# A change to a kernel

A Trainium2 kernel in Tile. Each change is traced through the code before it is run; then its result is given, and at the end why.

## The inputs

From the reference program:

~~~python
D_MODEL = 1024
BATCH = 1
SEQ = 512
DEPTH = 1
D_RNN = D_MODEL
RNN_HEADS = 8
RNN_HEAD_DIM = D_RNN // RNN_HEADS
RNN_CONV_WIDTH = 4
RGLRU_C = 8.0
D_CONV = D_MODEL
CONF_KERNEL = 31
D_FF = ((8 * D_MODEL // 3 + 127) // 128) * 128
N_BRANCH = 2
N_SUBLAYER = 3
FFN_RES_WEIGHT = 0.5
DEEPNORM_ALPHA = (2.0 * DEPTH) ** 0.25
DEEPNORM_BETA = (8.0 * DEPTH) ** -0.25
LN_EPS = 1e-5
IN_SPLITS = (D_RNN, 2 * D_RNN, 2 * D_RNN + 2 * D_CONV, 2 * D_RNN + 2 * D_CONV + D_MODEL)
D_IN = 2 * D_RNN + 2 * D_CONV + N_BRANCH * D_MODEL
_first_inputs = first_inputs
_narrow_inputs = first_inputs
CHUNK = 64
RMS_EPS = 1e-6
N_BRANCHES = 3
GLA_HEADS = 4
GLA_DK = 128
GLA_DV = 128
GLA_GATE_RANK = 16
GLA_GATE_NORM = 16.0
GLA_KEY_W = GLA_HEADS * GLA_DK
GLA_VAL_W = GLA_HEADS * GLA_DV
ATT_HEADS = 8
ATT_HD = 64
ATT_W = ATT_HEADS * ATT_HD
ATT_LEFT_CHUNKS = 8
REL_MAX = 256
REL_SIZE = REL_MAX + CHUNK
GDN_HEADS = 4
GDN_DK = 128
GDN_DV = 128
GDN_KEY_W = GDN_HEADS * GDN_DK
CONV_W = 4
def setup_inputs(seed=0):
    out = dict(first_inputs(seed))
    for name, value in second_inputs(seed + 1).items():
        if name != "x":
            out[name + "_2"] = value
    for name, value in third_inputs(seed + 2).items():
        if name != "x":
            out[name + "_3"] = value
    return out
def setup_inputs(seed=0):
    import zlib
    import numpy as np
    out = dict(_drawn_inputs(seed))
    spreads = {}
    factors = {}
    for name, (base, spread) in spreads.items():
        noise = np.random.default_rng([zlib.crc32(name.encode()), seed]).standard_normal(out[name].shape)
        drawn = base * np.exp(spread * noise) if base else spread * noise
        out[name] = __import__('jax').numpy.asarray(drawn.astype(out[name].dtype))
    for name, factor in factors.items():
        out[name] = (out[name] * factor).astype(out[name].dtype)
    return out
~~~

## The kernel

This version passes the check below. Parts that the changes do not touch are left out, as marked.

~~~python
import bisect
import heapq
from contextlib import ExitStack
import numpy as np
import concourse.bass as bass
from concourse import bacc as _bacc
from concourse import mybir
from concourse.bass_utils import run_bass_kernel_spmd
from concourse.tile import TileContext
F32 = mybir.dt.float32
F32R = mybir.dt.float32r
U8 = mybir.dt.uint8
AF = mybir.ActivationFunctionType
ALU = mybir.AluOpType
AXX = mybir.AxisListType.X
P = 128
T = 512
D = 1024
KD = D // P
NT = T // P
D_FF = 2816
ALPHA = 2.0 ** 0.25
NSLOT = 68
NF = 6
HG = 4
HT = 5
FULL = slice(0, T)
HALVES = (slice(0, T // 2), slice(T // 2, T))
WOFF = 4000
EOFF = 4500
CLAIM = ("sm", "acc")
SOFF = 2500
def _cols(a):
    return np.ascontiguousarray(np.asarray(a).reshape(-1, P).T)
PV = [
# ... lines 36 to 68 left out
PV_W = [8, 72, 8, 8, 8, 8, 8, 8, 32, 8, 8, 8, 8, 248, 8, 8, 8, 8, 4, 1, 48, 1, 8, 8, 8, 128, 32, 16, 8, 8, 16, 16]
PV_O = {}
_o = 0
for (_n, _), _w in zip(PV, PV_W):
    PV_O[_n] = (_o, _w)
    _o += _w
NPV = _o
CR = [
# ... lines 77 to 82 left out
CR_O = {}
# ... lines 84 to 87 left out
NCR = _o
# ... lines 89 to 103 left out
W_NAMES = [
# ... lines 105 to 110 left out
BLOCKED = {
# ... lines 112 to 117 left out
def blocked(w, cuts):
    keep = np.ones(w.shape[1], bool)
    for c0, n in cuts:
        keep[c0:c0 + n] = False
    w = w[:, keep]
    k, n = w.shape
    return np.ascontiguousarray(w.reshape(k // P, P, n // P, P).transpose(2, 1, 0, 3))
class Weights:
    def __init__(s, ap, cuts):
        s.ap, s.cuts = ap, cuts
    def get(s, r0, nk, c0, n=1):
        c = (c0 - sum(m for a, m in s.cuts if c0 >= a + m)) // P
        if n == 1:
            return s.ap[c, :, r0 // P:r0 // P + nk, :]
        return s.ap[c:c + n, :, r0 // P, :].rearrange("n p m -> p n m")
def prep(inp):
# ... lines 134 to 138 left out
    ga = np.repeat(i["gdn_a_log_2"].reshape(4), 4)
    db = np.tile(i["dt_bias_3"].reshape(32), 4)
    al = np.tile(i["a_log_3"].reshape(32), 4)
# ... lines 142 to 147 left out
    w2 = i["w_in_2"][0]
# ... lines 149 to 158 left out
    out["attb"] = np.ascontiguousarray(np.where(bad[None], np.float32(-1e30), bt))
    ws = i["w_spatial_3"][0]
    out["wsT"] = np.ascontiguousarray(ws.transpose(2, 0, 1))
    out["bsp"] = np.ascontiguousarray(np.broadcast_to(i["b_spatial_3"][0].reshape(1, -1), (P, 8 * P)))
    out["vng"] = np.ascontiguousarray(np.broadcast_to(i["v_norm_g_3"].reshape(1, -1), (P, D)))
    out["vnb"] = np.ascontiguousarray(np.broadcast_to(i["v_norm_b_3"].reshape(1, -1), (P, D)))
    out["cst"], out["m8"], out["rst"] = _consts()
    return out
class VA:
    __slots__ = ("t", "chain", "shape", "reg")
    def __init__(s, t, chain, shape, reg=(0, 1, 2, 3)):
        s.t, s.chain, s.shape, s.reg = t, chain, tuple(shape), reg
    def __getitem__(s, ix):
        full = ix if isinstance(ix, tuple) else (ix,)
        sh = []
        for d, n in enumerate(s.shape):
            if d < len(full):
                if isinstance(full[d], slice):
                    sh.append(len(range(*full[d].indices(n))))
            else:
                sh.append(n)
        reg = s.reg
        if len(reg) == 4 and len(full) > 1 and not s.t.psum:
            if isinstance(full[1], int):
                a, b = full[1], full[1] + 1
            else:
                a, b, _ = full[1].indices(s.shape[1])
            if len(s.shape) == 2 or s.shape[1] == 4:
                n = s.shape[1]
                reg = tuple(range(a * 4 // n, (b * 4 - 1) // n + 1))
        return VA(s.t, s.chain + ((0, ix, None),), sh, reg)
    def rearrange(s, pat, **kw):
        lhs, rhs = [q.split() for q in pat.replace("(", " ( ").replace(")", " ) ").split("->")]
        size, d, grp = dict(kw), 0, None
        for tok in lhs:
            if tok == "(":
                grp = []
            elif tok == ")":
                n = s.shape[d]
                for g in grp:
                    n //= size.get(g, 1)
                for g in grp:
                    size.setdefault(g, n)
                grp, d = None, d + 1
            elif grp is not None:
                grp.append(tok)
            else:
                size[tok] = s.shape[d]
                d += 1
        sh, grp = [], None
        for tok in rhs:
            if tok == "(":
                grp = 1
            elif tok == ")":
                sh.append(grp)
                grp = None
            elif grp is not None:
                grp *= size[tok]
            else:
                sh.append(size[tok])
        return VA(s.t, s.chain + ((1, pat, kw),), sh, s.reg)
    def bitcast(s, dt):
        return VA(s.t, s.chain + ((2, dt, None),), s.shape, s.reg)
    def unsqueeze(s, d):
        return VA(s.t, s.chain + ((3, d, None),), s.shape[:d] + (1,) + s.shape[d:], s.reg)
    def to_broadcast(s, sh):
        return VA(s.t, s.chain + ((4, list(sh), None),), sh, s.reg)
# ... lines 226 to 240 left out
    def cols(s):
        n = 1
        for d in s.shape[1:]:
            n *= d
        return n
class VT:
    __slots__ = ("make", "slot", "real", "writer", "readers", "left", "psum", "dt", "live", "name", "queue")
    def __init__(s, make, slot, psum, dt, name=""):
        s.make, s.slot, s.psum, s.dt, s.name = make, slot, psum, dt, name
        s.real, s.left, s.live = None, 0, False
        s.writer, s.readers = [None] * 4, [[], [], [], []]
        s.queue = []
class Op:
    __slots__ = ("i", "eng", "fn", "a", "kw", "cost", "lat", "prio", "deps", "succ", "wait", "tiles", "start", "func", "t0", "parked", "ins", "outs")
TABLES = [
    ("exp", {AF.Exp, AF.Tanh}),
    ("sigmoid", {AF.Sigmoid, AF.Tanh}),
    ("lnexp", {AF.Ln, AF.Exp}),
    ("sqrt", {AF.Sqrt}),
    ("gelu", {AF.Gelu}),
    ("gelut", {AF.Gelu_apprx_tanh}),
    ("silu", {AF.Silu}),
    ("ars", {AF.Abs_reciprocal_sqrt}),
]
ANYTAB = {AF.Copy, AF.Identity, AF.Square, AF.Relu, AF.Abs}
TEMP = {
    "att_b": 2, "att_p": 2, "att_pt": 5, "gdn_al": 4, "gdn_r": 5, "gdn_sq": 7, "gla_e": 2, "gla_a": 5,
    "junk": 3, "gla_S": 3, "gla_kt": 3, "gla_st": 5, "gla_kh": 5, "rq": 5, "lnq": 5, "lnt": 1, "sg": 4,
    "ada": 7, "ada0": 16, "adaps": 4, "adaacc": 2, "thi": 2, "tlo": 3, "h": 2, "u": 2, "ssd_row": 2, "ssd_e": 2,
    "ssd_er": 2, "ssd_cb": 3, "ssd_bt": 2, "w8": 4, "w0": 6, "w0p": 12,
}
LAT = {("PE", "PE"): 0, ("DVE", "DVE"): 127, ("ACT", "ACT"): 143, ("PE", "DVE"): 200, ("PE", "ACT"): 200,
       ("DVE", "PE"): 260, ("ACT", "PE"): 260}
RESERVE = 7
AHEAD = 7
NEAR = 400
class Rec:
    def __init__(s, k, eng, obj):
        s.k, s.eng, s.obj = k, eng, obj
    def __getattr__(s, name):
        fn = getattr(s.obj, name)
        return lambda *a, **kw: s.k.record(s.eng, name, fn, a, kw)
class Pri:
    def __init__(s, k, off):
        s.k, s.off = k, off
    def __enter__(s):
        s.k.off += s.off
    def __exit__(s, *e):
        s.k.off -= s.off
        return False
class Program:
    def __init__(s):
        s.ops, s.off, s.caps, s.big = [], 0, {}, False
    def record(s, eng, name, fn, a, kw):
        o = Op()
        o.i, o.eng, o.fn, o.a, o.kw = len(s.ops), eng, fn, a, kw
        o.prio = o.i + s.off
        if eng == "PE" and not s.big:
            o.prio -= SOFF
        ins, outs = [], []
        pos = list(a)
        first = kw.get("out", pos[0] if pos else None)
# ... lines 303 to 314 left out
        after, hold = kw.pop("after", None), kw.pop("hold", None)
# ... lines 316 to 344 left out
        o.ins, o.outs = [v.t for v in ins], [v.t for v in outs]
# ... lines 346 to 348 left out
        s.ops.append(o)
    def price(s, o, name, first, ins, outs, pos, kw):
        n = first.cols if isinstance(first, VA) else 0
        if o.eng == "PE":
# ... lines 353 to 403 left out
    def order(s):
# ... lines 405 to 407 left out
        for o in ops:
            o.succ = []
            o.start = None
            o.wait = len(o.deps)
            o.parked = None
            o.t0 = 0.0
# ... lines 414 to 429 left out
        done, table, now = 0, None, 0.0
        out = []
        head = 0
        def lacking(o):
# ... lines 434 to 448 left out
            return None
        def wake(key):
            for e in engs:
                q = parked.get((key, e))
                while q:
                    i = heapq.heappop(q)
                    if ops[i].parked == key:
                        ops[i].parked = None
                        heapq.heappush(ready[e], (ops[i].prio, i))
                        break
        while done < len(ops):
# ... lines 460 to 479 left out
            while again:
                again = False
                for e in engs:
# ... lines 483 to 541 left out
                    for q in o.succ:
# ... lines 543 to 545 left out
                        if so.wait == 0:
                            heapq.heappush(pend, (so.t0, q))
                            heapq.heappush(events, so.t0)
            while events and events[0] <= now:
                heapq.heappop(events)
            if done < len(ops):
                if not events:
                    raise RuntimeError(f"no order found: {len(ops) - done} left, free {free}")
                now = heapq.heappop(events)
        s.time = now
        return out
    def emit(s, order):
        for o in order:
            for t in o.tiles:
                if t.real is None:
                    t.real = t.make()
            a = [v.real() if isinstance(v, VA) else v for v in o.a]
            kw = {q: v.real() if isinstance(v, VA) else v for q, v in o.kw.items()}
            o.fn(*a, **kw)
class K(Program):
    switch = 800
    def __init__(s, nc, tc, I, O, ctx):
        super().__init__()
        s.nc, s.tc, s.I, s.O = nc, tc, I, O
        s.V, s.A, s.E = Rec(s, "DVE", nc.vector), Rec(s, "ACT", nc.scalar), Rec(s, "PE", nc.tensor)
        s.D, s.G = Rec(s, "DMA", nc.sync), Rec(s, "POOL", nc.gpsimd)
        s.cpool = ctx.enter_context(tc.tile_pool(name="const", bufs=1))
        s.sb = ctx.enter_context(tc.tile_pool(name="sb", bufs=1))
        s.pp = ctx.enter_context(tc.tile_pool(name="pp", bufs=1, space=bass.MemoryType.PSUM))
        s.WB, s.WR = 6, 3
        s.nconst = 0
        s.pvt = s.const(NPV)
        s.ident = s.const(P)
        with s.pri(-3 * WOFF):
            s.D.dma_start(s.pvt, I["pv"])
            s.D.dma_start(s.ident, I["cst"][:, 0:P])
        s.U = s.const(P)
        s.D.dma_start(s.U, I["cst"][:, P:2 * P])
        s.ones = s.const(P)
        s.V.memset(s.ones, 1.0)
        s.eps6 = s.const(1)
        s.V.memset(s.eps6, 1e-6)
        s.ones_r = s.const(P, F32R)
        s.A.copy(s.ones_r, s.ones)
        s.eps12 = s.const(1)
        s.V.memset(s.eps12, 1e-12)
        s.eps5 = s.const(1)
        s.V.memset(s.eps5, 1e-5)
    def pri(s, off):
        return Pri(s, off)
    def pv(s, name, j=None):
        o, w = PV_O[name]
        if j is None:
            return s.pvt[:, o:o + w]
        return s.pvt[:, o + j:o + j + 1]
    def parts(s, name, n):
        return [t[:, q * P:(q + 1) * P] for t in (s.c(name) for _ in range(n)) for q in range(4)]
    def const(s, w, dt=F32, parts=P):
        s.nconst += 1
        nm = f"k{s.nconst}"
        return VA(VT(lambda: s.cpool.tile([parts, w], dt, name=nm, tag=nm), None, False, dt), (), (parts, w))
    def tile(s, w, dt, tag, bufs, name):
        s.caps[tag] = bufs
        return VA(VT(lambda: s.sb.tile([P, w], dt, tag=tag, name=name, bufs=bufs), tag, False, dt, name), (), (P, w))
    def c(s, name="c", w=T, dt=F32, tag="c", bufs=NSLOT):
        return s.tile(w, dt, tag, bufs, name)
    def small(s, w, name="small", bufs=8, tag=None):
        return s.tile(w, F32, tag or f"s{w}", bufs, name)
    def dram(s, rows, name, w=T):
        return VA(VT(lambda: s.tc.dram_tile([rows, w], F32, name=name), None, False, F32), (), (rows, w))
    def ps(s, tag="sm", name=None):
        n = {"mm": 4, "sm": 3, "acc": 1}[tag]
        s.caps[tag] = n
        return VA(VT(lambda: s.pp.tile([P, T], F32, tag=tag, name=name or tag, bufs=n), tag, True, F32, name), (), (P, T))
    def finish(s):
        order = s.order()
        with s.tc.manual_schedule():
            s.emit(order)
    def newpair(s):
        return s.c("hi", dt=F32R), s.c("lo", dt=F32R)
    def pair(s, src, out=None, sl=FULL):
        hi, lo = out or s.newpair()
        s.A.copy(hi[:, sl], src)
        s.V.tensor_tensor(lo[:, sl], src, hi.bitcast(F32)[:, sl], ALU.subtract)
        return hi, lo
    def total(s, p, src, split=True):
        if split:
            hi, lo = s.c("thi", dt=F32R)[:, :src.shape[1]], s.c("tlo", dt=F32R)[:, :src.shape[1]]
            s.pair(src, (hi, lo))
            s.E.matmul(p, s.ones_r, hi, start=True, stop=False)
            s.E.matmul(p, s.ones_r, lo, start=False, stop=True)
        else:
            s.E.matmul(p, s.ones, src, start=True, stop=True)
    def pair_scaled(s, src, col):
        hi, lo = s.newpair()
        s.A.activation(hi, src, AF.Copy, scale=col)
        s.V.scalar_tensor_tensor(lo, src, col, hi.bitcast(F32), ALU.mult, ALU.subtract)
        return hi, lo
    def warm(s, func, after):
        s.A.activation(s.small(1, "warm", bufs=2), after[:, 0:1], func)
    def wload(s, src, kk, mw):
        n = kk * mw
        with s.pri(-WOFF):
            raw = s.tile(D, F32, "wraw", s.WR, "wraw")[:, :n]
            hi = s.tile(D, F32R, "whi", s.WB, "whi")[:, :n]
            lo = s.tile(D, F32R, "wlo", s.WB, "wlo")[:, :n]
# ... lines 652 to 658 left out
        return hi.rearrange("p (k m) -> p k m", m=mw), lo.rearrange("p (k m) -> p k m", m=mw)
    def wcols(s, nk, w, c0, mw, row0):
        ws = []
        for k0 in range(0, nk, 8):
            kk = min(8, nk - k0)
            src = w.get(row0 + k0 * P, kk, c0)
            ws.append(s.wload(src, kk, mw))
        return ws
    def gemm(s, xs, w, c0, evac, row0=0):
        s.gemm_w(xs, s.wcols(len(xs), w, c0, P, row0), evac, FULL)
    def gemm_halves(s, xs, specs):
        ws = [s.wcols(len(xs), w, c0, P, row0) for w, c0, evac, row0 in specs]
        for sl in HALVES:
            for (_, _, evac, _), wt in zip(specs, ws):
                s.gemm_w(xs, wt, evac, sl)
    def gemm_w(s, xs, ws, evac, sl):
        nk = len(xs)
        ps = s.ps("mm")[:, :sl.stop - sl.start]
        s.big = True
        for k, (xh, xl) in enumerate(xs):
            wh, wl = ws[k // 8]
            wh, wl = wh[:, k % 8], wl[:, k % 8]
            s.E.matmul(ps, wh, xh[:, sl], start=k == 0, stop=False)
            s.E.matmul(ps, wh, xl[:, sl], start=False, stop=False)
            s.E.matmul(ps, wl, xh[:, sl], start=False, stop=k == nk - 1)
        s.big = False
        with s.pri(-EOFF):
            evac(ps, sl)
    def outer(s, mats):
        tags = ["mm"] * 4 + ["acc", "sm"]
        pss = [s.ps(t, "outer") for t in tags[:sum(n for _, _, n in mats)]]
        got = {}
        def load(q):
            for w, c0, n in mats:
                raw = s.c("w0")[:, :n * P]
                hi, lo = s.c("w0p", dt=F32R)[:, :n * P], s.c("w0p", dt=F32R)[:, :n * P]
                s.D.dma_start(raw.rearrange("p (n m) -> p n m", m=P), w.get(q * P, 1, c0, n))
                s.pair(raw, (hi, lo), slice(0, n * P))
                got.setdefault(q, []).extend((hi[:, j * P:(j + 1) * P], lo[:, j * P:(j + 1) * P]) for j in range(n))
        def mult(q, x):
            s.big = True
            for ps, (wh, wl) in zip(pss, got[q]):
                s.E.matmul(ps, wh, x[0], start=q == 0, stop=False)
                s.E.matmul(ps, wh, x[1], start=False, stop=False)
                s.E.matmul(ps, wl, x[0], start=False, stop=q == KD - 1)
            s.big = False
        return load, mult, pss
    def gemm_f32(s, xs, specs, halves=False):
        ws = []
        for w, c0, _, row0 in specs:
            with s.pri(-WOFF):
                raw = s.tile(D, F32, "wraw", s.WR, "wraw").rearrange("p (k m) -> p k m", m=P)
                s.D.dma_start(raw, w.get(row0, KD, c0))
            ws.append(raw)
        for sl in HALVES if halves else (FULL,):
            for (_, _, evac, _), wt in zip(specs, ws):
                ps = s.ps("mm")[:, :sl.stop - sl.start]
                s.big = True
                for k, x in enumerate(xs):
                    s.E.matmul(ps, wt[:, k], x[:, sl], start=k == 0, stop=k == KD - 1)
                s.big = False
                with s.pri(-EOFF):
                    evac(ps, sl)
    def gemm_tm(s, xs, w, c0, evac):
        nk = len(xs)
        pss = [s.ps("mm") for _ in range(NT)]
        s.big = True
        for k0 in range(0, nk, 2):
            wh, wl = s.wload([w.get((k0 + j) * P, 1, c0, NT) for j in range(2)], 2, T)
            for tb in range(NT):
                sl = slice(tb * P, (tb + 1) * P)
                for k in (k0, k0 + 1):
                    xh, xl = xs[k]
                    s.E.matmul(pss[tb], xh[:, sl], wh[:, k - k0], start=k == 0, stop=False)
                    s.E.matmul(pss[tb], xl[:, sl], wh[:, k - k0], start=False, stop=False)
                    s.E.matmul(pss[tb], xh[:, sl], wl[:, k - k0], start=False, stop=k == nk - 1)
        s.big = False
        with s.pri(-EOFF):
            for tb in range(NT):
                evac(tb, pss[tb])
    def rstd(s, v, scale, eps, tile, tmp, tmp2):
        A, V = s.A, s.V
        A.activation(tile, v, AF.Abs_reciprocal_sqrt, bias=eps[:v.shape[0]], scale=scale)
        V.tensor_scalar(tmp, v, scale, eps[:v.shape[0]], ALU.mult, ALU.add)
        V.tensor_tensor(tmp2, tile, tile, ALU.mult)
        V.scalar_tensor_tensor(tmp2, tmp2, -0.5, tmp, ALU.mult, ALU.mult)
        V.scalar_tensor_tensor(tile, tmp2, 1.5, tile, ALU.add, ALU.mult)
        return tile
    def softplus(s, y, shape_w, name, **kw):
        A, V = s.A, s.V
        w = shape_w
        parts = iter(s.parts("sp", 2) if w == P else [s.small(w, bufs=8) for _ in range(6)])
        e = next(parts)
        A.activation(e, y, AF.Abs)
        A.activation(e, e, AF.Exp, scale=-1.0)
# ... lines 754 to 772 left out
    def __init__(s, k, xs):
        s.k, s.t, s.tmp = k, xs, None
    def add(s, m, sl=FULL):
        k, t = s.k, s.t[m][:, sl]
        if m == 0:
            p = k.ps()
            k.E.matmul(p, k.ones, t, start=True, stop=True)
            piv = k.c("lnpiv")
            k.A.activation(piv, p, AF.Copy, scale=1.0 / P)
            for q in s.t:
                k.V.tensor_tensor(q, q, piv, ALU.subtract)
            s.sq, s.sd = k.c("lnsq"), k.c("lnsd")
            k.A.activation(s.sq, t, AF.Square)
        else:
            q = k.c("lnq")[:, sl]
            k.A.activation(q, t, AF.Square)
            k.V.tensor_tensor(s.sd[:, sl], (s.t[0] if m == 1 else s.sd)[:, sl], t, ALU.add)
            k.V.tensor_tensor(s.sq[:, sl], s.sq[:, sl], q, ALU.add)
    def finish(s, eps, sl=FULL):
        k = s.k
        w = sl.stop - sl.start
        if s.tmp is None:
            s.tmp = [k.c(n) for n in ("lne", "lne2", "lnvar", "lnr", "lnt")]
        e, e2, var, r, t2 = (q[:, sl] for q in s.tmp)
        pd, pq = k.ps()[:, :w], k.ps()[:, :w]
        k.E.matmul(pd, k.ones, s.sd[:, sl], start=True, stop=True)
        k.E.matmul(pq, k.ones, s.sq[:, sl], start=True, stop=True)
        k.A.activation(e2, pd, AF.Square, scale=1.0 / D)
        k.A.activation(e, pd, AF.Copy, scale=1.0 / D)
        k.V.scalar_tensor_tensor(var, pq, 1.0 / D, e2, ALU.mult, ALU.subtract)
        k.rstd(var, 1.0, eps, r, e2, t2)
        for t in s.t:
            k.V.tensor_tensor(t[:, sl], t[:, sl], e, ALU.subtract)
            k.V.tensor_tensor(t[:, sl], t[:, sl], r, ALU.mult)
        return s.t
class LayerNorm2:
    def __init__(s, k):
        s.k, s.t, s.rm = k, [], None
    def add(s, t):
        s.t.append(t)
        if len(s.t) == 2:
            s.run = s.k.c("lnrun")
        if len(s.t) > 1:
            s.k.V.tensor_tensor(s.run, s.t[0] if len(s.t) == 2 else s.run, t, ALU.add)
    def finish(s, eps, sl):
        k = s.k
        if s.rm is None:
            s.e, s.rm = k.c("lne"), RmsSum(k)
        e = s.e[:, sl]
        p = k.ps()[:, :sl.stop - sl.start]
        k.E.matmul(p, k.ones, s.run[:, sl], start=True, stop=True)
        k.A.activation(e, p, AF.Copy, scale=1.0 / D)
        for t in s.t:
            k.V.tensor_tensor(t[:, sl], t[:, sl], e, ALU.subtract)
            s.rm.add(t, sl)
        r = s.rm.finish(D, eps, sl)
        for t in s.t:
            k.V.tensor_tensor(t[:, sl], t[:, sl], r[:, sl], ALU.mult)
        return s.t
class RmsPE:
    def __init__(s, k):
        s.k, s.n = k, 0
    def add(s, t, sl):
        k = s.k
        if s.n == 0:
            s.p, s.sl = k.ps("acc")[:, :sl.stop - sl.start], sl
        q = k.c("rq")[:, sl]
        k.A.activation(q, t[:, sl], AF.Square)
        k.E.matmul(s.p, k.ones, q, start=s.n == 0, stop=s.n == KD - 1)
        s.n += 1
    def finish(s, n, eps):
        k = s.k
        r, a, b = (k.c(m)[:, s.sl] for m in ("rr", "rt", "rt2"))
        return k.rstd(s.p, 1.0 / n, eps, r, a, b)
class RmsSum:
    def __init__(s, k):
        s.k, s.q, s.tmp = k, None, None
    def add(s, t, sl=FULL, col=None):
        k = s.k
        kw = {} if col is None else dict(scale=col)
        if s.q is None:
            s.q = k.c("rmsq")
            s.fresh = {0, 1}
        hs = {0, 1} if sl is FULL else {HALVES.index(sl)}
        if hs <= s.fresh:
            s.fresh -= hs
            k.A.activation(s.q[:, sl], t[:, sl], AF.Square, **kw)
        else:
            q = k.c("rq")[:, sl]
            k.A.activation(q, t[:, sl], AF.Square, **kw)
            k.V.tensor_tensor(s.q[:, sl], s.q[:, sl], q, ALU.add)
    def finish(s, n, eps, sl=FULL, also=None, split=False):
        k = s.k
        if s.tmp is None:
            s.tmp = [k.c(m) for m in ("rr", "rt", "rt2")]
        r, a, b = (q[:, sl] for q in s.tmp)
        p = k.ps()[:, :sl.stop - sl.start]
        if also is None:
            k.total(p, s.q[:, sl], split)
        else:
            k.E.matmul(p, k.ones, s.q[:, sl], start=True, stop=False)
            k.E.matmul(p, also[1], also[0].q[:, sl], start=False, stop=True)
        k.rstd(p, 1.0 / n, eps, r, a, b)
        return s.tmp[0]
def conv_first(k, acc, src, wcol, bcol):
    if bcol is None:
        k.A.activation(acc, src, AF.Copy, scale=wcol)
    else:
        k.A.activation(acc, src, AF.Identity, scale=wcol, bias=bcol)
def conv_taps(k, acc, src, wcols):
    for sh in sorted(wcols):
        k.V.scalar_tensor_tensor(acc[:, sh:], src[:, :T - sh], wcols[sh], acc[:, sh:], ALU.mult, ALU.add)
def swiglu(k, us, wg, g0, wu, u0, wd, down, done=()):
    parts = ((0, 8), (8, 15), (15, 22))
    for pi, (a, b) in enumerate(parts):
        last = pi == len(parts) - 1
        mids, tmp = {}, {}
        def evs(cc):
            def ev_g(ps, sl):
                if cc not in tmp:
                    tmp[cc] = k.c("sg")
                k.A.activation(tmp[cc][:, sl], ps, AF.Silu)
            def ev_u(ps, sl):
                t = tmp[cc][:, sl]
                k.V.tensor_tensor(t, t, ps, ALU.mult)
                mids[cc] = k.pair(t, mids.get(cc), sl)
            return ev_g, ev_u
        specs = []
        for cc in range(a, b):
            eg, eu = evs(cc)
            specs += [(wg, g0 + cc * P, eg, 0), (wu, u0 + cc * P, eu, 0)]
        if pi == 0 and done:
            with k.pri(-EOFF):
                for j in range(len(done) // 2):
                    specs[2 * j][2](done[j], FULL)
                    specs[2 * j + 1][2](done[len(done) // 2 + j], FULL)
            specs = specs[len(done):]
        elif pi == 0:
            k.gemm_halves(us, specs[:HG])
            specs = specs[HG:]
        for w, c0, ev, r0 in specs:
            k.gemm(us, w, c0, ev)
        ms = [mids[cc] for cc in range(a, b)]
        def evd(m):
            return lambda ps, sl: down(last, m, ps, sl)
        for m in range(KD - HT if last else KD):
            k.gemm(ms, wd, m * P, evd(m), row0=a * P)
        if last:
            k.gemm_halves(ms, [(wd, m * P, evd(m), a * P) for m in range(KD - HT, KD)])
def block1(k):
    nc, I, A, V, E = k.nc, k.I, k.A, k.V, k.E
    csil = k.const(KD)
    A.activation(csil, k.pv("c"), AF.Silu)
    modc = k.const(72)
    cbc = [k.c("cbc") for _ in range(2)]
    def cb(q):
        return cbc[q // 4][:, (q % 4) * P:(q % 4 + 1) * P]
    def ada(j, on_pe, n=4):
        w = n * P
        tmp = k.c("adaps")
# ... lines 933 to 935 left out
        for q in range(KD):
            if q * w % T == 0:
                t = k.c("ada0" if j < 2 * KD else "ada").rearrange("p (k m) -> p k m", m=w)
                src = I["ada_w"][q * P:(q + T // w) * P, j * P:j * P + w]
                k.D.dma_start(t, src.rearrange("(k p) m -> p k m", p=P))
            raw = t[:, q % (T // w)]
            if on_pe:
                E.matmul(p, cb(q), raw, start=q == 0, stop=q == KD - 1)
            elif q == 0:
                V.tensor_scalar(acc, raw, csil[:, q:q + 1], None, ALU.mult)
            else:
                V.scalar_tensor_tensor(acc, raw, csil[:, q:q + 1], acc, ALU.mult, ALU.add)
# ... lines 948 to 954 left out
    def mod(i):
        return modc[:, i * KD:(i + 1) * KD]
    x, us = [None] * KD, [k.newpair() for _ in range(KD)]
# ... lines 958 to 961 left out
    load, mult, done = k.outer([(I["ffn1_w_gate"], 0, 3), (I["ffn1_w_up"], 0, 3)])
    def fetch(q):
        x[q] = k.c("x")
        k.D.dma_start(x[q], I["xT"][q * P:(q + 1) * P])
        load(q)
# ... lines 967 to 984 left out
        A.activation(x[q], x[q], AF.Copy, scale=ALPHA)
    later = list(range(16, 72, 4))
    def bg(n):
        for _ in range(n):
            if later:
                ada(later.pop(0), False)
    def gate_col(i, f, name):
        t = k.const(KD)
        V.tensor_scalar(t, mod(i), f, f, ALU.mult, ALU.add)
        return t
    def affine(i, g, b, name):
        a2 = k.const(KD)
        b2 = k.const(KD)
        V.tensor_scalar(a2, mod(i + 1), 1.0, None, ALU.add)
        V.tensor_tensor(b2, a2, b, ALU.mult)
        V.tensor_tensor(b2, b2, mod(i), ALU.add)
        V.tensor_tensor(a2, a2, g, ALU.mult)
        return a2, b2
    def scaled(g, b, name):
        g2 = k.const(KD)
        b2 = k.const(KD)
        V.tensor_scalar(g2, g, ALPHA, None, ALU.mult)
        V.tensor_scalar(b2, b, ALPHA, None, ALU.mult)
        return g2, b2
    def modulated(ln, eps, a2, b2, ga, ba, u32=None):
        us = [k.newpair() for _ in range(KD)]
        for sl in HALVES:
            with k.pri(-EOFF):
                zn = ln.finish(eps, sl)
                for q in range(KD):
                    u = (u32[q] if u32 else k.c("u"))[:, sl]
                    A.activation(u, zn[q][:, sl], AF.Identity, scale=a2[:, q:q + 1], bias=b2[:, q:q + 1])
                    k.pair(u, us[q], sl)
        for q in range(KD):
            A.activation(zn[q], zn[q], AF.Identity, scale=ga[:, q:q + 1], bias=ba[:, q:q + 1])
        return zn, us
    ln = LayerNorm(k, x)
    st = {}
    def down1(last, m, ps, sl):
        if "g1" not in st:
            st["g1"] = gate_col(2, 0.5, "g1h")
        V.scalar_tensor_tensor(x[m][:, sl], ps, st["g1"][:, m:m + 1], x[m][:, sl], ALU.mult, ALU.add)
        if last:
            ln.add(m, sl)
    org = k.gemm
    cnt = [0]
    def gemm_bg(*a, **kw):
        org(*a, **kw)
        cnt[0] += 1
        if cnt[0] % 3 == 0:
            bg(1)
    k.gemm = gemm_bg
    swiglu(k, us, I["ffn1_w_gate"], 0, I["ffn1_w_up"], 0, I["ffn1_w_down"], down1, done)
    k.gemm = org
    bg(72)
    a2, b2 = affine(3, k.pv("ln1_g"), k.pv("ln1_b"), "m2")
    ga, ba = scaled(k.pv("ln1_g"), k.pv("ln1_b"), "r2")
    u32 = [k.c("u32") for _ in range(KD)]
    base, us = modulated(ln, k.eps5, a2, b2, ga, ba, u32)
    w_in = I["w_in"]
    glu = [k.c("glu") for _ in range(KD)]
    specs = []
    for m in range(KD):
        def ev_b(ps, sl, m=m):
            A.activation(glu[m][:, sl], ps, AF.Sigmoid)
        def ev_a(ps, sl, m=m):
            V.tensor_tensor(glu[m][:, sl], glu[m][:, sl], ps, ALU.mult)
# ... lines 1052 to 1054 left out
    for w, c0, ev, r0 in specs[NF:]:
# ... lines 1056 to 1059 left out
        def ev(ps, sl):
            t = k.c("xr")
            conv_first(k, t, ps, cw(3, m), k.pv("rnn_conv_b", m))
            conv_taps(k, t, ps, {sh: cw(3 - sh, m) for sh in (1, 2, 3)})
            xr.append(t)
# ... lines 1065 to 1083 left out
        E.matmul(pr, wr(h), xr[h], start=True, stop=True)
        r = k.c("rg_r")
        A.activation(r, pr, AF.Sigmoid, bias=k.pv("rglru_b_r", h))
        pi = k.ps()
        E.matmul(pi, wi(h), xr[h], start=True, stop=True)
        ii = k.c("rg_i")
        A.activation(ii, pi, AF.Sigmoid, bias=k.pv("rglru_b_i", h))
# ... lines 1091 to 1094 left out
        A.activation(t, rs[h], AF.Tanh, scale=plam[:, h:h + 1])
        A.activation(rs[h], rs[h], AF.Exp, scale=nlam[:, h:h + 1])
# ... lines 1097 to 1115 left out
        def ev(ps, sl):
            t = k.c("gelu")
            A.activation(t, ps, AF.Gelu_apprx_tanh)
            hr.append(t)
# ... lines 1120 to 1123 left out
            def ev(ps, sl):
                t = k.c("gate")
                A.activation(t, ps, AF.Sigmoid)
                gates[b, m] = t
# ... lines 1128 to 1132 left out
    for m in range(KD):
        k.gemm(hrp, I["rnn_w_proj"], m * P,
               lambda ps, sl: V.tensor_tensor(gates[0, m], gates[0, m], ps, ALU.mult))
    hbp = [k.newpair() for _ in range(KD)]
    for sl in HALVES:
        with k.pri(-EOFF):
            hb = lnc.finish(k.eps5, sl)
            for m in range(KD):
                t = hb[m][:, sl]
                A.activation(t, t, AF.Silu, scale=k.pv("conf_ln_g", m), bias=k.pv("conf_ln_b", m))
                k.pair(t, hbp[m], sl)
    mg, specs = [k.newpair() for _ in range(KD)], []
    for m in range(KD):
        def ev(ps, sl, m=m):
            t = gates[1, m][:, sl]
            V.tensor_tensor(t, t, ps, ALU.mult)
            V.tensor_tensor(t, t, gates[0, m][:, sl], ALU.add)
            k.pair(t, mg[m], sl)
        specs.append((I["conf_w_proj"], m * P, ev, 0))
    k.gemm_halves(hbp, specs[:HG])
    for w, c0, ev, _ in specs[HG:]:
        k.gemm(hbp, w, c0, ev)
    g2 = gate_col(5, 1.0, "g2p")
    ln = LayerNorm(k, base)
    def ev_mix(m):
        def ev(ps, sl):
            V.scalar_tensor_tensor(base[m][:, sl], ps, g2[:, m:m + 1], base[m][:, sl], ALU.mult, ALU.add)
            ln.add(m, sl)
        return ev
    tail_halves(k, mg, I["mix_w_out"], ev_mix)
    a3, b3 = affine(6, k.pv("ln2_g"), k.pv("ln2_b"), "m3")
    ga, ba = scaled(k.pv("ln2_g"), k.pv("ln2_b"), "r3")
    base3, us = modulated(ln, k.eps5, a3, b3, ga, ba)
    g3 = gate_col(8, 0.5, "g3h")
    ln3 = LayerNorm(k, base3)
    def down2(last, m, ps, sl):
        V.scalar_tensor_tensor(base3[m][:, sl], ps, g3[:, m:m + 1], base3[m][:, sl], ALU.mult, ALU.add)
        if last:
            ln3.add(m, sl)
    swiglu(k, us, I["ffn2_w_gate"], 0, I["ffn2_w_up"], 0, I["ffn2_w_down"], down2)
    def final(sl):
        zn = ln3.finish(k.eps5, sl)
        for q in range(KD):
            t = zn[q][:, sl]
            A.activation(t, t, AF.Identity, scale=k.pv("ln3_g", q), bias=k.pv("ln3_b", q))
        return zn
    return final
def loadx(k, q):
    t = k.c("x")
    k.D.dma_start(t, k.I["xT"][q * P:(q + 1) * P])
    return t
def tail_halves(k, xs, w, evs):
    for m in range(KD - HT):
        k.gemm(xs, w, m * P, evs(m))
    k.gemm_halves(xs, [(w, m * P, evs(m), 0) for m in range(KD - HT, KD)])
def normed(k, x, R, col, out, sl):
    for q in range(KD):
        t = k.c("h")[:, sl]
        k.V.scalar_tensor_tensor(t, x[q][:, sl], col(q), R if R.shape[1] < T else R[:, sl], ALU.mult, ALU.mult)
        k.pair(t, out[q], sl)
def rms_normed(k, rm, eps, x, col):
    hs = [k.newpair() for _ in range(KD)]
    for sl in HALVES:
        with k.pri(-EOFF):
            normed(k, x, rm.finish(D, eps, sl), col, hs, sl)
    return hs
def bc(v, sh):
    return v.unsqueeze(len(v.shape)).to_broadcast(sh)
def blk(v):
    return v.rearrange("p (c i) -> p c i", i=P)
def spill(k, x, name):
    d = k.dram(D, name)
    for q in range(KD):
        k.D.dma_start(d[q * P:(q + 1) * P], x[q])
    return d
def unspill(k, d, q, after):
    t = k.c("xb")
    k.D.dma_start(t, d[q * P:(q + 1) * P], after=after)
    return t
def residual(k, xs, w, xd, x, rm):
    def ev_out(m):
        def ev(ps, sl):
            if len(x) == m:
                x.append(unspill(k, xd, m, xs[0][0]))
            t = x[m][:, sl]
            k.V.tensor_tensor(t, t, ps, ALU.add)
            rm.add(x[m], sl)
        return ev
    tail_halves(k, xs, w, ev_out)
def small_proj(k, hs, src, m):
    w = k.c("w8")[:, :KD * m]
    k.D.dma_start(w, src.rearrange("p k m -> p (k m)"))
    wh = k.c("w8", dt=F32R)[:, :KD * m]
    wl = k.c("w8", dt=F32R)[:, :KD * m]
    k.A.copy(wh, w)
    k.V.tensor_tensor(wl, w, wh.bitcast(F32), ALU.subtract)
    p = k.ps("mm")
    v = lambda t: t.rearrange("p (k m) -> p k m", m=m)
    wh, wl = v(wh), v(wl)
    for q, (xh, xl) in enumerate(hs):
# ... lines 1233 to 1238 left out
def head_out(k, os, ss, n, gates, gcol):
    A, V, E = k.A, k.V, k.E
# ... lines 1241 to 1253 left out
def gla(k, q, kk, v, lrab):
    A, V, E = k.A, k.V, k.E
# ... lines 1256 to 1272 left out
        A.activation(ab, p, AF.Abs, bias=k.pv("gla_b_gate_2", h))
        g = k.c("gla_g")
        V.tensor_scalar(g, p, k.pv("gla_b_gate_2", h), 0.0, ALU.add, ALU.min)
        A.activation(ab, ab, AF.Exp, scale=-1.0)
        A.activation(ab, ab, AF.Ln, bias=1.0)
# ... lines 1278 to 1280 left out
    for h in range(4):
        g = gs[h]
        S = k.c("gla_S")
# ... lines 1284 to 1310 left out
        A.activation(kh, kh, AF.Exp, scale=1.0 / 16.0)
        A.activation(g, g, AF.Exp, scale=1.0 / 16.0)
# ... lines 1313 to 1317 left out
        kt, st = k.c("gla_kt"), k.c("gla_st")
# ... lines 1319 to 1339 left out
def gdn(k, q, kk, v, lrab):
    A, V, E = k.A, k.V, k.E
# ... lines 1342 to 1402 left out
    st = []
# ... lines 1404 to 1426 left out
        A.activation(d, d, AF.Exp, scale=-1.0)
# ... lines 1428 to 1443 left out
        st.append(dict(vb=vb, kb=kb, kd=kd, at=g1, A=d, qg=grow))
    for h in range(4):
        a = st[h]["A"]
        X, Y = k.c("gdn_X"), k.c("gdn_Y")
# ... lines 1448 to 1481 left out
        A.activation(w, p, AF.Copy, scale=-1.0)
        st[h]["w"] = w
    ss = k.small(16, "gdnss", tag="keep16", bufs=4)
    S = None
    os = []
    for c in range(NT):
        sl = slice(c * P, (c + 1) * P)
# ... lines 1489 to 1508 left out
        if c < NT - 1:
# ... lines 1510 to 1519 left out
            S = S2
    return os, ss
def attention(k, q, kk, v):
    A, V, E = k.A, k.V, k.E
# ... lines 1524 to 1562 left out
def block2(k, final):
    I, A, V, E = k.I, k.A, k.V, k.E
    hs = [k.newpair() for _ in range(KD)]
    for sl in HALVES:
# ... lines 1567 to 1573 left out
    w = I["w_in_2"]
    def fm(c0, fn, halves=False):
        res = [k.c("pj") for _ in range(4)]
        specs = [(w, c0 + m * P, lambda ps, sl, m=m: fn(m, res[m][:, sl], ps), 0) for m in range(4)]
        if halves:
            k.gemm_halves(hs, specs)
        else:
            for _, c, ev, _ in specs:
                k.gemm(hs, w, c, ev)
        return res
    def tm(c0, func):
        res = [k.c("pj") for _ in range(NT)]
        k.gemm_tm(hs, w, c0, lambda tb, ps: A.activation(res[tb], ps, func))
        return res
# ... lines 1588 to 1595 left out
        def cv(m, t, ps):
            wc = lambda tap: k.pv("gdn_conv_w_2", tap * 12 + part * 4 + m)
            conv_first(k, t, ps, wc(3), None)
            conv_taps(k, t, ps, {sh: wc(3 - sh) for sh in (1, 2, 3)})
            A.activation(t, t, AF.Silu)
# ... lines 1601 to 1610 left out
    def branch(i, prs, wb):
        for m in range(KD):
            box = {}
            def ev_g(ps, sl):
                box["t"] = k.c("mgate")
                A.activation(box["t"], ps, AF.Sigmoid)
            def ev_o(ps, sl):
                t = box["t"]
                V.tensor_tensor(t, t, ps, ALU.mult)
                if y[m] is not None:
                    V.tensor_tensor(t, t, y[m], ALU.add)
                y[m] = t
# ... lines 1623 to 1633 left out
    rm2, rm3 = RmsSum(k), RmsSum(k)
    def down(last, m, ps, sl):
        V.tensor_tensor(x[m][:, sl], x[m][:, sl], ps, ALU.add)
        if last:
            rm2.add(x[m], sl)
            rm3.add(x[m], sl, col=k.pv("final_norm_g_2", m))
# ... lines 1640 to 1645 left out
    for sl in HALVES:
# ... lines 1647 to 1649 left out
    R = rm2.finish(D, k.eps6)
# ... lines 1651 to 1653 left out
def gmlp(k, hs, w, us):
    I, A, V, E = k.I, k.A, k.V, k.E
    v = [[None, None] for _ in range(NT)]
    for half in range(2):
        def ev(tb, ps):
            t = k.c("gm_v")
            A.activation(t, ps, AF.Gelu)
            v[tb][half] = t
        k.gemm_tm(hs, w, D + half * T, ev)
    st = k.small(48, "gm_st", bufs=1)
    mv = k.small(8, "gm_mv", bufs=1, tag="gm_mv")
    for tb in range(NT):
        for half in range(2):
# ... lines 1667 to 1670 left out
    for half in range(2):
# ... lines 1672 to 1678 left out
    ws = []
    for half in range(2):
# ... lines 1681 to 1685 left out
    for half in range(2):
# ... lines 1687 to 1700 left out
def block3(k, xd, hs, out):
    I, A, V, E = k.I, k.A, k.V, k.E
    w = I["w_in_3"]
    us = [k.c("gm_u") for _ in range(KD)]
    specs = [(w, m * P, lambda ps, sl, m=m: A.activation(us[m][:, sl], ps, AF.Gelu), 0) for m in range(KD)]
    k.gemm_halves(hs, specs[:HG])
    for _, c0, ev, _ in specs[HG:]:
        k.gemm(hs, w, c0, ev)
    NH = 32
# ... lines 1710 to 1712 left out
    yr, da, _, _ = k.parts("ssd_y", 1)
# ... lines 1714 to 1733 left out
    cf, ef = k.c("ssd_cf"), k.c("ssd_cf")
# ... lines 1735 to 1741 left out
    for m in range(KD):
        box = {}
        def ev_g(ps, sl):
            box["t"] = k.c("mga")
            A.activation(box["t"], ps, AF.Sigmoid, bias=k.pv("b_gates_3", m))
        def ev_p(ps, sl):
            V.tensor_tensor(box["t"], box["t"], ps, ALU.mult)
            mrg.append(box["t"])
# ... lines 1750 to 1754 left out
    def conv(ch, name):
        t = k.c(name)
        def ev(ps, sl):
            wc = lambda tap: k.pv("conv_w_3", tap * 32 + ch)
            conv_first(k, t, ps, wc(3), k.pv("conv_b_3", ch))
            conv_taps(k, t, ps, {sh: wc(3 - sh) for sh in (1, 2, 3)})
            A.activation(t, t, AF.Silu)
        k.gemm(hs, w, 4096 + ch * P, ev)
        return t
    for g in range(8):
# ... lines 1765 to 1769 left out
            def ev(ps, sl):
                t = k.c("ssd_z")
                A.activation(t, ps, AF.Silu)
                z.append(t)
# ... lines 1774 to 1852 left out
        R = rm.finish(2 * P, k.eps6, split=True)
# ... lines 1854 to 1856 left out
        if g == 3:
            def ev1(ps, sl):
                t = k.c("pb")
                A.copy(t, ps)
                part.append(t)
# ... lines 1862 to 1865 left out
    for m in range(KD):
        box = {}
        def ev_g(ps, sl):
            box["t"] = k.c("mgb")
            A.activation(box["t"], ps, AF.Sigmoid, bias=k.pv("b_gates_3", KD + m))
        def ev_p(ps, sl):
            V.tensor_tensor(part[m], part[m], ps, ALU.add)
            V.tensor_tensor(part[m], part[m], box["t"], ALU.mult)
            t = unspill(k, md, m, box["t"])
            V.tensor_tensor(part[m], part[m], t, ALU.add)
            mp.append(k.pair(part[m]))
# ... lines 1877 to 1883 left out
    NQ = 4
    for qt in range(NQ):
        mids, specs = {}, []
        for cc in range(8):
            def ev(ps, sl, cc=cc):
                t = k.c("sg")[:, sl]
                A.activation(t, ps, AF.Relu)
                V.tensor_tensor(t, t, ps, ALU.mult)
                mids[cc] = k.pair(t, mids.get(cc), sl)
# ... lines 1893 to 1896 left out
        for w, c0, ev, _ in specs:
            k.gemm(hs, w, c0, ev)
        ms = [mids[cc] for cc in range(8)]
        def down(m):
            def ev(ps, sl):
                t = x[m][:, sl]
                V.tensor_tensor(t, t, ps, ALU.add)
                if qt == NQ - 1:
                    rm.add(x[m], sl)
            return ev
# ... lines 1907 to 1909 left out
    for sl in HALVES:
        with k.pri(-EOFF):
            R = rm.finish(D, k.eps6, sl)
# ... lines 1913 to 1916 left out
def program(k, out):
    xd, hs = block2(k, block1(k))
    block3(k, xd, hs, out)
def build(nc, arrays):
    I = {n: nc.dram_tensor(n, a.shape, mybir.dt.from_np(a.dtype), kind="ExternalInput").ap() for n, a in arrays.items()}
    for n, cuts in BLOCKED.items():
        I[n] = Weights(I[n], cuts)
    out = nc.dram_tensor("outT", (D, T), F32, kind="ExternalOutput").ap()
    with TileContext(nc) as tc, ExitStack() as ctx:
        k = K(nc, tc, I, out, ctx)
        program(k, out)
        k.finish()
def kernel(**inputs):
    arrays = prep(inputs)
    nc = _bacc.Bacc("TRN2", target_bir_lowering=False, num_devices=1)
    build(nc, arrays)
    r = run_bass_kernel_spmd(nc, [arrays], core_ids=[0])
    return np.ascontiguousarray(np.asarray(r.results[0]["outT"]).T)[None]
~~~

## The check

Each version is built for the chip and then run in the instruction-level simulator with its race detector on. The run must end, and the outputs must be finite and agree with the reference within bounds. A version can fail by a data race, a semaphore race, a deadlock, NaN or inf, wrong values, a read of memory that it has not written, or a refusal by the build. The simulator fills memory that was never written with NaN and refuses most reads of bytes that still belong to an earlier tile. Tile gives a tile its slot at its first write; tiles of one tag take their slots in the order in which the code first writes them, while other ready work may be reordered; a deadlock over slots is found when the kernel is built.

## Change 1, to the kernel above

~~~diff
--- before.py
+++ after.py
@@ -178,7 +178,7 @@
             else:
                 sh.append(n)
         reg = s.reg
-        if len(reg) == 4 and len(full) > 1 and not s.t.psum:
+        if len(reg) == 4 and len(full) > 1 and (not s.t.psum or s.t.name == "seven"):
             if isinstance(full[1], int):
                 a, b = full[1], full[1] + 1
             else:
@@ -267,7 +267,7 @@
     "att_b": 2, "att_p": 2, "att_pt": 5, "gdn_al": 4, "gdn_r": 5, "gdn_sq": 7, "gla_e": 2, "gla_a": 5,
     "junk": 3, "gla_S": 3, "gla_kt": 3, "gla_st": 5, "gla_kh": 5, "rq": 5, "lnq": 5, "lnt": 1, "sg": 4,
     "ada": 7, "ada0": 16, "adaps": 4, "adaacc": 2, "thi": 2, "tlo": 3, "h": 2, "u": 2, "ssd_row": 2, "ssd_e": 2,
-    "ssd_er": 2, "ssd_cb": 3, "ssd_bt": 2, "w8": 4, "w0": 6, "w0p": 12,
+    "ssd_er": 2, "ssd_cb": 3, "ssd_bt": 2, "w8": 4, "w0": 6, "w0p": 12, "wsum": 2, "st": 4, "cf": 4,
 }
 LAT = {("PE", "PE"): 0, ("DVE", "DVE"): 127, ("ACT", "ACT"): 143, ("PE", "DVE"): 200, ("PE", "ACT"): 200,
        ("DVE", "PE"): 260, ("ACT", "PE"): 260}
@@ -573,6 +573,7 @@
         s.sb = ctx.enter_context(tc.tile_pool(name="sb", bufs=1))
         s.pp = ctx.enter_context(tc.tile_pool(name="pp", bufs=1, space=bass.MemoryType.PSUM))
         s.WB, s.WR = 6, 3
+        s.spare = []
         s.nconst = 0
         s.pvt = s.const(NPV)
         s.ident = s.const(P)
@@ -703,6 +704,113 @@
                 s.E.matmul(ps, wl, x[0], start=False, stop=q == KD - 1)
             s.big = False
         return load, mult, pss
+    def seven_inputs(s, us, u32):
+        H = KD // 2
+        t1, t2 = HALVES
+        A, V = s.A, s.V
+        out = [[], [], [], []]
+        for q in range(H):
+            a, b = u32[q], u32[q + H]
+            f1, f2 = s.c("cf"), s.c("cf")
+            c5, c6, c3, c7 = f1[:, t1], f1[:, t2], f2[:, t1], f2[:, t2]
+            V.tensor_tensor(c5, b[:, t2], a[:, t2], ALU.subtract)
+            V.scalar_tensor_tensor(c6, c5, -1.0, a[:, t1], ALU.mult, ALU.subtract)
+            V.scalar_tensor_tensor(c3, c6, -1.0, b[:, t1], ALU.mult, ALU.subtract)
+            V.tensor_tensor(c7, a[:, t1], a[:, t2], ALU.subtract)
+            for o, f in zip(out, (c5, c6, c7, c3)):
+                p = s.c("s7", dt=F32R)
+                hi, lo = p[:, t1], p[:, t2]
+                A.copy(hi, f)
+                V.tensor_tensor(lo, f, hi.bitcast(F32), ALU.subtract)
+                o.append((hi, lo))
+        s5, s6, s7, s3 = out
+        h = lambda x, t: (x[0][:, t], x[1][:, t])
+        return dict(P1=[h(us[q], t1) for q in range(H)], P2=[h(us[q + H], t1) for q in range(H)], P3=s3,
+                    P4=[h(us[q + H], t2) for q in range(H)], P5=s5, P6=s6, P7=s7)
+    def seven(s, ins, specs):
+        H = KD // 2
+        V, A = s.V, s.A
+        (w1, c1, ev1), (w2, c2, ev2) = specs
+        W = T
+        ws = {}
+        def half():
+            if not s.spare:
+                for tag, dt in (("whi", F32R), ("wlo", F32R)):
+                    t = s.tile(D, dt, tag, s.WB, tag)
+                    s.spare.append([t[:, W:], t[:, :W]])
+            r = [q.pop() for q in s.spare]
+            if not s.spare[0]:
+                s.spare = []
+            return r
+        def split(key, raw, src=None):
+            hi, lo = half()
+            A.copy(hi, raw)
+            if src is None:
+                V.tensor_tensor(lo, raw, hi.bitcast(F32), ALU.subtract)
+            else:
+                A.activation(lo, hi.bitcast(F32), AF.Copy, scale=-1.0)
+                s.G.dma_start(lo.rearrange("p (k m) -> p k m", m=P), src, accum_op=ALU.add)
+            ws[key] = [q.rearrange("p (k m) -> p k m", m=P) for q in (hi, lo)]
+        with s.pri(-WOFF):
+            g, u = (s.tile(D, F32, "wraw", s.WR, "wraw") for _ in range(2))
+            s.D.dma_start(g.rearrange("p (k m) -> p k m", m=P), w1.get(0, KD, c1))
+            s.D.dma_start(u.rearrange("p (k m) -> p k m", m=P), w2.get(0, KD, c2))
+            b11, b21, b12, b22 = g[:, :W], g[:, W:], u[:, :W], u[:, W:]
+            x4, x2 = s.c("wsum"), s.c("wsum")
+            split("P1", b11, w1.get(0, H, c1))
+            V.tensor_tensor(x4, b12, b22, ALU.add)
+            V.tensor_tensor(b12, b12, b11, ALU.add)
+            V.tensor_tensor(x2, b12, b22, ALU.add)
+            split("P6", x2)
+            split("P5", b12)
+            split("P2", b21, w1.get(H * P, H, c1))
+            split("P7", x4)
+            V.tensor_tensor(x2, x2, b21, ALU.add)
+            split("P4", x2)
+            split("P3", b22, w2.get(H * P, H, c2))
+        t1, t2 = HALVES
+        sums = [q for _ in range(4) for q in (lambda p: (p[:, t1], p[:, t2]))(s.ps("mm", "seven"))]
+        def prod(key):
+            ps = sums.pop(0)
+            s.big = True
+            wh, wl = ws[key]
+            for q in range(H):
+                xh, xl = ins[key][q]
+                s.E.matmul(ps, wh[:, q], xh, start=q == 0, stop=False, after=ps)
+                s.E.matmul(ps, wh[:, q], xl, start=False, stop=False)
+                s.E.matmul(ps, wl[:, q], xh, start=False, stop=q == H - 1)
+            s.big = False
+            return ps
+        def add(out, a, b):
+            V.tensor_tensor(out, a, b, ALU.add)
+        e1, e2 = s.c("st"), s.c("st")
+        u, v, x, y = e1[:, t1], e1[:, t2], e2[:, t1], e2[:, t2]
+        p1 = prod("P1")
+        with s.pri(-EOFF):
+            A.copy(u, p1)
+        p6 = prod("P6")
+        with s.pri(-EOFF):
+            add(v, u, p6)
+        p5 = prod("P5")
+        with s.pri(-EOFF):
+            add(x, v, p5)
+        p2 = prod("P2")
+        with s.pri(-EOFF):
+            add(u, u, p2)
+            ev1(u, t1)
+        p7 = prod("P7")
+        with s.pri(-EOFF):
+            add(v, v, p7)
+            add(y, v, p5)
+            ev2(y, t2, True)
+        p4 = prod("P4")
+        with s.pri(-EOFF):
+            add(v, v, p4)
+            ev1(v, t2)
+        p3 = prod("P3")
+        with s.pri(-EOFF):
+            add(x, x, p3)
+            ev2(x, t1, True)
     def gemm_f32(s, xs, specs, halves=False):
         ws = []
         for w, c0, _, row0 in specs:
@@ -882,19 +990,22 @@
 def conv_taps(k, acc, src, wcols):
     for sh in sorted(wcols):
         k.V.scalar_tensor_tensor(acc[:, sh:], src[:, :T - sh], wcols[sh], acc[:, sh:], ALU.mult, ALU.add)
-def swiglu(k, us, wg, g0, wu, u0, wd, down, done=()):
-    parts = ((0, 8), (8, 15), (15, 22))
+def swiglu(k, us, wg, g0, wu, u0, wd, down, done=(), u32=None):
+    parts = ((0, 8), (8, 15), (15, 22)) if u32 is None else ((0, 6), (6, 12), (12, 17), (17, 22))
     for pi, (a, b) in enumerate(parts):
         last = pi == len(parts) - 1
         mids, tmp = {}, {}
         def evs(cc):
-            def ev_g(ps, sl):
+            def ev_g(ps, sl, neg=False):
                 if cc not in tmp:
                     tmp[cc] = k.c("sg")
                 k.A.activation(tmp[cc][:, sl], ps, AF.Silu)
-            def ev_u(ps, sl):
+            def ev_u(ps, sl, neg=False):
                 t = tmp[cc][:, sl]
-                k.V.tensor_tensor(t, t, ps, ALU.mult)
+                if neg:
+                    k.V.scalar_tensor_tensor(t, ps, -1.0, t, ALU.mult, ALU.mult)
+                else:
+                    k.V.tensor_tensor(t, t, ps, ALU.mult)
                 mids[cc] = k.pair(t, mids.get(cc), sl)
             return ev_g, ev_u
         specs = []
@@ -910,8 +1021,14 @@
         elif pi == 0:
             k.gemm_halves(us, specs[:HG])
             specs = specs[HG:]
-        for w, c0, ev, r0 in specs:
-            k.gemm(us, w, c0, ev)
+            if u32:
+                ins = k.seven_inputs(us, u32)
+        if u32:
+            for j in range(0, len(specs), 2):
+                k.seven(ins, [q[:3] for q in specs[j:j + 2]])
+        else:
+            for w, c0, ev, r0 in specs:
+                k.gemm(us, w, c0, ev)
         ms = [mids[cc] for cc in range(a, b)]
         def evd(m):
             return lambda ps, sl: down(last, m, ps, sl)
@@ -1162,14 +1279,15 @@
     tail_halves(k, mg, I["mix_w_out"], ev_mix)
     a3, b3 = affine(6, k.pv("ln2_g"), k.pv("ln2_b"), "m3")
     ga, ba = scaled(k.pv("ln2_g"), k.pv("ln2_b"), "r3")
-    base3, us = modulated(ln, k.eps5, a3, b3, ga, ba)
+    u32 = [k.c("u32") for _ in range(KD)]
+    base3, us = modulated(ln, k.eps5, a3, b3, ga, ba, u32)
     g3 = gate_col(8, 0.5, "g3h")
     ln3 = LayerNorm(k, base3)
     def down2(last, m, ps, sl):
         V.scalar_tensor_tensor(base3[m][:, sl], ps, g3[:, m:m + 1], base3[m][:, sl], ALU.mult, ALU.add)
         if last:
             ln3.add(m, sl)
-    swiglu(k, us, I["ffn2_w_gate"], 0, I["ffn2_w_up"], 0, I["ffn2_w_down"], down2)
+    swiglu(k, us, I["ffn2_w_gate"], 0, I["ffn2_w_up"], 0, I["ffn2_w_down"], down2, u32=u32)
     def final(sl):
         zn = ln3.finish(k.eps5, sl)
         for q in range(KD):
~~~

### Trace

1. The diff, hunk by hunk.
 - `VA.__getitem__`: a PSUM tile named "seven" now gets column regions (`reg`).
 - `TEMP`: limits for "wsum" 2, "st" 4, "cf" 4.
 - `K.__init__`: `s.spare = []`.
 - `seven_inputs`: reads `us`, `u32`; writes "cf" (f1, f2) and 16 "s7" F32R tiles.
 - `seven`: `whi`/`wlo` halves, two `wraw`, two `wsum`, four `mm` banks, two "st" tiles, accumulating DMAs on `s.G`.
 - `swiglu`: argument `u32`, four parts, a `neg` form in `ev_u`, calls to `seven`.
 - `block1`: FFN2 passes `u32`.

2. Is the region change sound? A "seven" tile is [128, 512], so `p[:, t1]` has `reg` (0, 1) and `p[:, t2]` has (2, 3). Two products share one bank. P1 sits in t1 and P6 in t2; P5/P2, P7/P4, and P3 alone follow. Seven of the eight halves in `sums` are popped. Each group closes with `stop` before the next opens in program order on PE, where matmuls complete in order. The Trainium skill's PSUM page says that a `first_mm` clears the bits of the whole bank but not the data, so P6's start leaves P1's sums readable. P6's writes could meet the ACT read of P1 in one bank. The first matmul carries `after=ps`, handled in left-out lines of `record`, and Tile serializes same-bank pairs of different engines within a tensor. No collision is shown.

3. Is the algebra right? Let A11 = first K half at t1, A12 = second K half at t1, A21 and A22 likewise at t2. B11 and B21 are gate halves, B12 and B22 up halves.
 - `c5` = A22 − A21; `c6` = −c5 − A11 = A21 − A22 − A11; `c3` = −c6 − A12; `c7` = A11 − A21.
 - P5's weight is B12+B11, P6's is B11+B12+B22, P7's is B12+B22, P4's is the sum of all four, P3's is B22.
 - u = P1+P2 = A11·B11 + A12·B21, the gate at t1.
 - v after P6 and P7 = A21·B11 − A22(B11+B12+B22); adding P4 gives A21·B11 + A22·B21, the gate at t2.
 - y = that v before P4, plus P5 = −(A21·B12 + A22·B22), minus the up at t2.
 - x = P1+P6+P5+P3 = −(A11·B12 + A12·B22), minus the up at t1.
 The signs agree with `neg=True` on both `ev2` calls. The formulas stand.

4. Weight splits. `b12` is changed in place to B12+B11 after `x4` was formed from the old value, then `x2` = b12+b22. P5 splits the changed `b12`, as needed. For P1, P2 and P3, `lo` is written as −hi by ACT, then `accum_op=ALU.add` adds the source from DRAM, giving raw − hi. The Trainium skill's DMA page puts accumulate and cast on SWDGE, and the DMA is issued from `s.G`, which is gpsimd. The destination [128, 4, 128] matches `w1.get(0, H, c1)`. Whether `record` counts the destination as an input is in left-out lines.

5. Halves of `whi`/`wlo`. `half()` pops `t[:, :W]` first and then `t[:, W:]`, for both tags, and drops the list once empty. Seven splits per call leave one half over for the next call. Both views are 512 columns of a 1024-column tile, and each is written by its split before its matmuls. Nothing is read before its write here.

6. Loop counts. Part (0, 6) gives 12 specs; `gemm_halves` takes 4, leaving 8, so `seven` runs four times with cc = 2..5. Part (6, 12) runs six times and the last two parts five each, ending at cc = 21. `ins` is built at pi == 0 and kept. Each pair is (gate, up) of the same cc, so `ev1` and `ev2` share `tmp[cc]`.

7. Slot demand on "c": `us` 16, "s7" 16, `base3` 8, `mids` 12, plus "sg" 4, "wsum" 2 and "st" 4 make 62 of 68 before the statistics tiles. The exact total depends on the left-out scheduler lines, so no overflow can be shown.

8. Who writes each half of the "sg" tile, and when? In the old path, `gemm` ran the gate's evacuation for a range before the up's. Follow the new order for cc = 2, the first call:
 - After P2: `ev1(u, t1)`. Since `cc not in tmp`, `tmp[cc] = k.c("sg")`, and ACT writes `tmp[cc][:, t1]`, columns 0 to 255.
 - After P7: `ev2(y, t2, True)`. Here `t = tmp[cc][:, sl]` is columns 256 to 511, and `k.V.scalar_tensor_tensor(t, ps, -1.0, t, ALU.mult, ALU.mult)` reads `t` as its second tensor input.
 - After P4: `ev1(v, t2)`, the first Silu write to columns 256 to 511.

9. Could something else have written columns 256 to 511 of this tile before that read? The only earlier operation on the tile is the Silu at t1. No `ev1` with t2 comes before `ev2(y, t2, True)`; the gate at t2 does not exist yet, since it needs P4.

10. Could the scheduler move the later Silu ahead? `record` gives operations indices in program order, and dependence runs from earlier writers. For regions 2 and 3 of the tile, `writer` starts as `[None] * 4`, so the multiply finds no writer to wait for. The later Silu writes a region that an earlier operation read and wrote, so it must follow. In addition, `ev1(v, t2)` uses `v`, changed by `add(v, v, p4)` after `y` was formed from it. The wrong order is fixed by the program, not by timing.

11. What does the read meet? The "sg" name has four places and the "c" slots were used by many tiles in the FFN1 and mixing code. The new tile took its slot with the t1 write, and its second half still holds bytes of an earlier tile, or was never written. The simulator refuses the former and holds NaN in the latter. Even without a refusal, `k.pair(t, mids.get(cc), sl)` would split the product of stale data into `mids`, and the later Silu on `tmp` would no longer reach `mids`.

12. The t1 side, for contrast: `ev1(u, t1)` comes after P2 and `ev2(x, t1, True)` after P3, so its gate is in place. Only the second half of every cc from 2 to 21 is affected.

13. Weighing. The product algebra, splits, bank sharing and loop counts hold on the printed lines; accumulate handling and the slot total rest on left-out lines. The certain fault is `ev2(y, t2, True)` ahead of `ev1(v, t2)`: on every schedule DVE reads 256 columns of a fresh "sg" tile that nothing has written under that name. It is met in the first `seven` call of FFN2, ahead of any output comparison. The forecast is a refused read of unwritten or foreign bytes, with NaN or wrong values as the lesser alternatives.

Verdict before the run: it reads memory that it has not written, or goes out of bounds (chance of passing: 4 in 100).

### Result

The version read memory that it had not written, or went out of bounds.

~~~text
RuntimeError: Attempt to read data for sbuf tensor sg_7632 (id: 1132) accessed memory that's potentially conflicting with
  - u32_6973 (line 610, 
~~~

## Trying a fix

Steps 8 to 11 found this fault: sg_7632 is the tile of `tmp[cc]`, and u32_6973 is the earlier tile whose bytes its unwritten t2 half still holds; the message is cut after line 610. A repair must place `ev1(v, t2)` ahead of `ev2(y, t2, True)`.

~~~diff
--- before.py
+++ after.py
@@ -803,9 +803,9 @@
             add(v, v, p7)
             add(y, v, p5)
-            ev2(y, t2, True)
         p4 = prod("P4")
         with s.pri(-EOFF):
             add(v, v, p4)
             ev1(v, t2)
+            ev2(y, t2, True)
         p3 = prod("P3")
         with s.pri(-EOFF):
~~~

The Silu now writes columns 256 to 511 before the multiply reads them. `y` keeps its sum, since `add(y, v, p5)` still precedes `add(v, v, p4)` and `e2` already lives until the t1 up result. No tile is added. The remaining risk is what the stopped run hid: the accumulating DMA in `record` and the rounding of the seven-product sums. The same order error occurs nowhere else in `seven`. Chance of passing: 85 in 100.

The patched version passed the check.

The pass confirms that the t2 gate has to be written before its up value is multiplied in. It cures the fault, and the seven products stay. It gives up only the early place of the t2 up evacuation, which needs that gate anyway. The run tested the accumulating DMA and shared banks only together, so neither of them is proven alone, and the patched version was not run on a chip.

## Why change 1 failed

The deciding rule is stated with the check: the simulator refuses most reads of bytes that still belong to an earlier tile, and the multiply's read of `t` is one of them. The order of the calls comes from the code. Before the change, the specs listed `wg` before `wu` for each `cc`, and each range was evacuated in that order.

A chip would be harmed too (not run): `k.pair(t, mids.get(cc), sl)` would split stale data times the up value, and the later Silu never reaches `mids`.

The trace in hindsight. The forecast was right, by the real cause. Steps 8 and 9 decided it by setting the second-half read beside the later first write.

Step 5, "leave one half over for the next call", is false for every second call: each `whi`/`wlo` tile pair serves two splits, so the first call takes four pairs for its seven splits and leaves one half over; the second uses it plus three new pairs and leaves none.

The message settles step 11's alternatives: the bytes belonged to an earlier tile. Steps 2, 4 and 7 rested on left-out lines (`after`, accumulate handling, slot total); the build, which change 1 got through, had already answered the slot total, and the patched version, which keeps those lines, answers the other two for the simulator only.

To carry over. When a change reorders operations that write and read one tile by ranges, check for each range that its first write comes before every read of it.
